# A change to a kernel

A Trainium2 kernel in raw Bass. Each change is traced through the code before it is run; then its result is given, and at the end why.

## The inputs

From the reference program:

~~~python
D_MODEL = 2048
BATCH = 1
SEQ = 256
DEPTH = 1
HEAD_DIM = 64
NSA_WIDTH = D_MODEL // 2
NSA_HEADS = NSA_WIDTH // HEAD_DIM
NSA_KV_HEADS = NSA_HEADS // 4
NSA_KV_WIDTH = NSA_KV_HEADS * HEAD_DIM
CMP_BLOCK = 32
CMP_STRIDE = 16
CMP_HIDDEN = 4 * HEAD_DIM
SEL_BLOCK = 64
SEL_TOPK = 16
WINDOW = 512
Q_BLOCK = 128
SEL_FORCE = 1.0e4
MLSTM_WIDTH = D_MODEL // 4
MLSTM_HEADS = 4
MLSTM_HEAD_DIM = MLSTM_WIDTH // MLSTM_HEADS
MLSTM_CHUNK = 64
MLSTM_CONV = 4
CONV_CHANNELS = D_MODEL // 4
CONV_WIDTH = 31
MIX_WIDTH = NSA_WIDTH + MLSTM_WIDTH + CONV_CHANNELS
IN_SPLITS = (NSA_WIDTH, NSA_KV_WIDTH, NSA_KV_WIDTH, NSA_KV_WIDTH, NSA_KV_WIDTH, NSA_KV_WIDTH, NSA_KV_WIDTH, 3 * NSA_HEADS, MLSTM_WIDTH, MLSTM_WIDTH, MLSTM_WIDTH, MLSTM_WIDTH, MLSTM_HEADS, MLSTM_HEADS, 2 * CONV_CHANNELS)
IN_WIDTH = sum(IN_SPLITS)
N_GROUPS = 4
EXPERTS_PER_GROUP = 8
N_EXPERTS = N_GROUPS * EXPERTS_PER_GROUP
EXPERT_HIDDEN = D_MODEL // 4
TOP_K_INNER = 2
MOE_BLOCK = 128
NORM_EPS = 1e-6
~~~

The reference program's inputs, by name, type and shape:

~~~text
x: float32 [1, 256, 2048]
attn_norm_g: float32 [1, 2048]
w_in: float32 [1, 2048, 5688]
cmp_pos_k: float32 [1, 32, 64]
cmp_w1_k: float32 [1, 2048, 256]
cmp_w2_k: float32 [1, 256, 64]
cmp_pos_v: float32 [1, 32, 64]
cmp_w1_v: float32 [1, 2048, 256]
cmp_w2_v: float32 [1, 256, 64]
nsa_out_g: float32 [1, 1024]
mlstm_conv_w: float32 [1, 4, 1024]
mlstm_conv_b: float32 [1, 1024]
mlstm_i_bias: float32 [1, 4]
mlstm_f_bias: float32 [1, 4]
mlstm_out_g: float32 [1, 512]
conv_w: float32 [1, 31, 512]
conv_b: float32 [1, 512]
conv_ln_g: float32 [1, 512]
conv_ln_b: float32 [1, 512]
w_out: float32 [1, 2048, 2048]
ffn_norm_g: float32 [1, 2048]
router_w_group: float32 [1, 2048, 4]
router_b_group: float32 [1, 4]
router_w_expert: float32 [1, 2048, 32]
router_b_expert: float32 [1, 4, 8]
expert_w_gate: float32 [1, 32, 2048, 512]
expert_w_up: float32 [1, 32, 2048, 512]
expert_w_down: float32 [1, 32, 512, 2048]
final_norm_g: float32 [2048]
~~~

## The kernel

This version passes the check below. Parts that the changes do not touch are left out, as marked.

~~~python
from contextlib import ExitStack
import concourse.bass as bass
import numpy as np
from concourse import mybir
F32 = mybir.dt.float32
I32 = mybir.dt.int32
ALU = mybir.AluOpType
ACT = mybir.ActivationFunctionType
AX = mybir.AxisListType.X
P = 128
T = 256
TT = T // P
D = 2048
DK = D // P
DH = 64
HEADS, GROUPS, HPG = 16, 4, 4
CMP_N, CMP_J = 15, 16
ML_H, ML_D = 4, 128
CT = 4
TAPS, ML_TAPS = 31, 4
EPS, LN_EPS = 1e-6, 1e-5
NEG = -1.0e30
E, EG, EI = 32, 4, 8
SLOTS = 64
RING = 6
# ... lines 26 to 32 stand in the diff
NV = len(STEP)
FIRST = [STEP.index((q, 0)) for q in range(len(QUADS))]
GATHER_LATE = [GROUP_ORDER[q] in ("fixed", "twin") for q in range(len(QUADS))]
TWIN_BANK = 3
TWIN = FIRST[GROUP_ORDER.index("twin")]
WIDTH_AT = [width for quad in QUADS for width in quad]
LOAD = [v - (v > TWIN) for v in range(NV)]
def ranks():
    wide, small = 1, 1 + sum(w == 64 for q in range(1, len(QUADS)) if GROUP_ORDER[q] != "twin" for w in QUADS[q])
    for s in range(NV):
        if s < STATIC:
            yield E - STATIC + s
        elif s in (TWIN, TWIN + 1):
            yield 0
        elif WIDTH_AT[s] == 64:
            yield wide
            wide += 1
        else:
            yield small
            small += 1
RANK_AT = list(ranks())
def column_of(s):
    q, i = STEP[s]
    return sum(QUADS[q][:i])
def place_of(s):
    return STEP[s][0] % 2, column_of(s)
def scatters_at(s):
    q, i = STEP[s]
    twin = STEP[TWIN][0]
    if q in (0, twin):
        return []
# ... lines 64 to 72 stand in the diff
    return [((q - 1) % 2, t, cols) for t, cols in todo]
ADDS = [(s, *g) for s in range(NV) for g in scatters_at(s)]
ADDS += [(NV, (len(QUADS) - 1) % 2, t, cols) for t in range(TT) for cols in range(2)]
EARLY = len(ADDS) - 4
ADDS[EARLY:EARLY] = [(NV - 1, (len(QUADS) - 1) % 2, t, cols) for t in range(TT) for cols in (1, 0)]
ADDS_AT = [[n for n, g in enumerate(ADDS) if g[0] == s] for s in range(NV + 1)]
NG = len(ADDS)
HELD = P - WIDTH_AT[-1]
def added_at(s):
    return len([g for g in ADDS if g[0] < s])
def split_adds(s):
    n = ADDS_AT[s]
    half = 3 if s == NV - 1 else len(n) // 2
    return n[:half], n[half:]
def filled_by(n):
    return max(s for s in range(ADDS[n][0]) if place_of(s)[0] == ADDS[n][1]) + 1
def added_by(n, cols):
    return max([m for m in range(n) if ADDS[m][3] == cols], default=-1) + 1
PAR_DMAS = 14
ROUTER_DMAS = 11
OV_PE, OV_ACT, OV_DVE = 16, 13, 5
OV_BANK = [4, 2, 4, 2]
OV_BUF = 1
WIDTH = dict(q=1024, kc=256, vc=256, ks=256, vs=256, kw=256, vw=256, gate=48, mq=512, mk=512, mv=512, mo=512,
             mi=4, mf=4, ca=512, cg=512)
COL = dict(zip(WIDTH, np.cumsum([0] + list(WIDTH.values()))[:-1].tolist()))
SMALL = WIDTH["gate"] + WIDTH["mi"] + WIDTH["mf"]
SLABS = ["cg0", "cg1", "ca0", "ca1", "mq0", "mq1", "mk0", "mk1", "small", "kc0", "vc0", "ks0", "kw0",
         "w1k", "w1v", "vs0", "q0", "q1", "q2", "q3", "vw0", "mv0", "mv1", "mo0", "mo1"]
def projection_units():
    units = []
    for n, name in enumerate(SLABS):
        part, s = (name, 0) if name in ("small", "w1k", "w1v") else (name[:-1], int(name[-1]))
        if part in ("small", "mv", "mo", "vs", "vw"):
            units += [(n, part, "rows", s, t) for t in range(TT)]
        elif part in ("w1k", "w1v"):
            if part == "w1v":
                units.append((n, part, "hidden", 0, 0))
        elif part == "q":
            if s % 2:
                units += [(n, part, "heads", s // 2, i) for i in range(HPG)]
        else:
            units += [(n, part, "columns", s, i) for i in range(2)]
    return units
UNITS = projection_units()
def units_through(slab):
    if SLABS[slab] in ("w1k", "q0", "q2"):
        slab += 1
    return max(u for u, unit in enumerate(UNITS) if unit[0] == slab) + 1
def units_before(part):
    return min(u for u, unit in enumerate(UNITS) if unit[1] == part)
def units_with(part):
    return max(u for u, unit in enumerate(UNITS) if unit[1] == part) + 1
LATE = units_before("mv")
def unit_bank(u):
    return u % 4 if u < LATE else u % 2
OUT_SLOTS = [(1, 2), (3, 4), (0, 5), (1, 2)]
OUT_DMAS = 10
OUT_ORDER = [(0, 1), (1, 1), (0, 0), (1, 0), (2, 1), (2, 0), (3, 1), (3, 0)]
CHUNK_SLOT = [3, 4, 0, 5, 1, 2]
CHUNK_DMAS = [2, 2, 2, 2, 1, 1]
CHUNK_INC = [16 * n for n in CHUNK_DMAS]
SPARE, ASIDE, RESULTS = RING, RING + 1, RING + 2
TURN = [SPARE, 3, 4, 0, 5, 1, 2]
SLOT_OF = TURN[0:5] + [RESULTS] + TURN[5:7] + [ASIDE]
SLOT_OF += [TURN[(g - 9) % 7] for g in range(9, E * CHUNKS)]
PLACED = [16 * sum(CHUNK_DMAS[h % CHUNKS] for h in range(g + 1) if SLOT_OF[h] == SLOT_OF[g]) for g in range(E * CHUNKS)]
def held_by(g):
    return max([h for h in range(g) if SLOT_OF[h] == SLOT_OF[g]], default=None)
# ... lines 142 to 154 left out
BETWEEN_ACT = {after("small", 1): ["forget_logs"], after("vc", 1): ["ln_std", "conv_silu"],
# ... lines 156 to 164 left out
def build(nc, x, attn_norm_g, w_in, cmp_pos_k, cmp_w1_k, cmp_w2_k, cmp_pos_v, cmp_w1_v, cmp_w2_v, nsa_out_g,
# ... lines 166 to 168 left out
    with ExitStack() as ctx:
# ... lines 170 to 173 left out
        PS = ctx.enter_context(nc.psum_tensor("PS", [P, 8, 512], F32))
# ... lines 175 to 180 left out
        before = sb("before", [P, P])
# ... lines 182 to 394 left out
        sw_filled = sem("sw_filled")
        sw_saved = sem("sw_saved")
        sc_filled = sem("sc_filled")
        sc_added = sem("sc_added")
# ... lines 399 to 451 left out
        def _(sp):
# ... lines 453 to 459 left out
            for n, name in enumerate(SLABS):
# ... lines 461 to 465 left out
                if name == "small":
# ... lines 467 to 623 left out
        def _(pe):
# ... lines 625 to 739 left out
            def project(u):
                n, part, kind, s, i = UNITS[u]
                pe.wait_ge(w_loaded[n % RING], slab_at[n])
                if part == "small":
# ... lines 744 to 752 left out
                for k in range(DK):
                    if kind == "rows":
                        cols = SMALL if part == "small" else 256
# ... lines 756 to 788 left out
            late, pairs = [0], [0]
            def late_step():
                u, k = LATE + late[0] // DK, late[0] % DK
# ... lines 792 to 799 left out
                late[0] += 1
            def fill(steps):
                for _ in range(min(steps, LATE_STEPS - late[0])):
# ... lines 803 to 976 left out
                w = [half.rearrange("p (j n) -> p j n", j=4)
                     for half in halves_of(CHUNK_SLOT[c] if slot is None else slot)]
                for j in range(4):
                    for u in range(2):
                        mm = pe.matmul(PS[64 * u:64 * u + width, bank, :], XG[:, part, 4 * c + j, column:column + width],
                                       w[u][:, j, :], start=(c == 0 and j == 0), stop=(c == 3 and j == 3))
                return mm
            def gate_up_small(c, part, column, slot):
                w = [half.rearrange("p (j n) -> p j n", j=4) for half in halves_of(slot)]
                for pair in (0, 2):
                    for u in range(2):
                        for j in (pair, pair + 1):
                            r = 64 * u + 32 * (j % 2)
                            mm = pe.matmul(PS[r:r + 32, 0, :], XG[:, part, 4 * c + j, column:column + 32],
                                           w[u][:, j, :],
                                           start=(c == 0 and pair == 0), stop=(c == 3 and pair == 2))
                return mm
            def hidden_turn(width=SLOTS):
                for k in range(4):
                    if width == 32:
                        mm = pe.matmul(PS[:, 1, k * P:k * P + 64], Hs[:, k * P:(k + 1) * P], fold4[:, :],
                                       start=True, stop=True)
                        continue
                    mm = pe.transpose(PS[:, 1, k * P:(k + 1) * P], Hs[:, k * P:(k + 1) * P], ident[:, :])
                return mm
            def down(c, width=SLOTS, slot=None):
                slot = CHUNK_SLOT[c] if slot is None else slot
                w = whole(slot).rearrange("p (j n) -> p j n", j=2)
                for j in range(2):
                    k = 2 * (c - 4) + j
                    for b in range(2):
                        for half in range(2):
                            mm = pe.matmul(PS[64 * half:64 * half + width, 2 + b, :], hTe[:, k, 0:width],
                                           w[:, j, half * 1024 + b * 512:half * 1024 + (b + 1) * 512],
                                           start=(k == 0), stop=(k == 3))
                return mm
            def down_small(c, slot):
                w = whole(slot).rearrange("p (j n) -> p j n", j=2)
                for j in range(2):
                    k = 2 * (c - 4) + j
                    for b in range(4):
                        mm = pe.matmul(PS[32 * b:32 * b + 32, 2, :], hTe[:, k, 0:32], w[:, j, 512 * b:512 * b + 512],
                                       start=(k == 0), stop=(k == 3))
                return mm
            turns = [0]
            def scatter(n, blocks=(0, 1)):
                at, buf, t, cols = ADDS[n]
                if 0 in blocks:
                    pe.wait_ge(y_saved_a, filled_by(n))
                    pe.wait_ge(y_saved_d, filled_by(n))
                    pe.wait_ge(sw_saved, turns[0])
                    if added_by(n, cols):
                        pe.wait_ge(sc_added, added_by(n, cols))
                rows = HELD if at == NV - 1 else P
                for b in blocks:
                    mm = pe.matmul(PS[:, 4 + 2 * cols + b, :], SW[0:rows, buf, t * P:(t + 1) * P],
                                   Y2[0:rows, buf, (2 * cols + b) * 512:(2 * cols + b + 1) * 512], start=True, stop=True)
                if 1 in blocks:
                    mm.then_inc(sc_filled, 1)
            def turn_weights(s):
                q = STEP[s][0]
                n = added_at(s + 1)
                pe.wait_ge(selw_ready, q + 1)
                if added_by(n, 1):
                    pe.wait_ge(sc_added, added_by(n, 1))
                for t in range(TT):
                    mm = pe.transpose(PS[:, 6, t * P:(t + 1) * P], selw[:, t, :], ident[:, :])
                mm.then_inc(sw_filled, 1)
                turns[0] += 1
# ... lines 1046 to 1055 stand in the diff
                pe.wait_ge(sw_saved, len(QUADS) + 1)
                pe.wait_ge(sc_added, NG - 4)
                for t in range(TT):
                    for b in range(4):
                        mm = pe.matmul(PS[:, 4 * (1 - t) + b, :], last_sw[32 * b:32 * b + 32, t * P:(t + 1) * P],
                                       last_y[32 * b:32 * b + 32, :], start=True, stop=True)
                        if b % 2:
                            mm.then_inc(sc_filled, 1)
            def chunk_here(s, c):
                g = CHUNKS * LOAD[s] + c
                pe.wait_ge(e_loaded[SLOT_OF[g]], PLACED[g] + (slot_total + [0, 0, 0])[SLOT_OF[g]])
                return SLOT_OF[g]
            def gate_ups(s, c):
                part, column = STEP[s][0] % 2, column_of(s)
                if WIDTH_AT[s] == 32:
                    mm = gate_up_small(c, part, column, chunk_here(s, c))
                else:
                    mm = gate_up(c, part, column, WIDTH_AT[s], chunk_here(s, c))
                mm.then_inc(w_used[c], 1)
            def twin_gates(c):
                q, slot = STEP[TWIN][0], chunk_here(TWIN, c)
                mm = gate_up(c, q % 2, 0, SLOTS, slot)
                if c == 3:
                    mm.then_inc(twin_gate, 1)
                gate_up(c, q % 2, SLOTS, SLOTS, slot, TWIN_BANK).then_inc(w_used[c], 1)
            def turned_hidden(s):
                ahead, behind = split_adds(s)
                for n in ahead:
                    scatter(n)
                if not ahead and behind:
                    scatter(behind[0], (0,))
                pe.wait_ge(h_saved, s + 1)
                if s:
                    pe.wait_ge(hid_ready, s)
                if s == STATIC:
                    pe.wait_ge(slots_ready, 4)
                hidden_turn(WIDTH_AT[s]).then_inc(h_turned_e, 1)
                if not ahead and behind:
                    scatter(behind[0], (1,))
                elif behind:
                    for n in behind:
                        scatter(n)
            def downs(s):
                pe.wait_ge(hid_ready, s + 1)
                if s:
                    pe.wait_ge(y_saved_a, s)
                    pe.wait_ge(y_saved_d, s)
                for c in range(4, 6):
                    if WIDTH_AT[s] == 32:
                        mm = down_small(c, chunk_here(s, c))
                    else:
                        mm = down(c, WIDTH_AT[s], chunk_here(s, c))
                    if s == NV - 1 and c == 4:
                        mm.then_inc(w_used[c], 1)
                        keep_warm(3, 2)
                    elif s != TWIN:
                        mm.then_inc(w_used[c], 1)
                    elif c == 5:
                        mm.then_inc(twin_down, 1)
            def gather_room(q):
                pe.wait_ge(sel_ready, TT * (q + 1))
                pe.wait_ge(sw_saved, q)
                if added_by(added_at(FIRST[q]), 1):
                    pe.wait_ge(sc_added, added_by(added_at(FIRST[q]), 1))
            def gather_all(q):
                gather_room(q)
                for f in range(8):
                    gather(q, f)
            def first_gate_ups(q):
# ... lines 1125 to 1169 left out
            def overflow():
                wanted = pe.value_load(blk_i[0:1, 3 * BLOCKS:3 * BLOCKS + 1], min_val=0, max_val=BLOCKS)
                with pe.If(wanted > 0):
                    with pe.Fori(0, BLOCKS) as b:
                        with pe.If(wanted > b):
                            pe.wait_ge(ov_sel, b + 1)
                            pe.wait_ge(sc_added, EARLY)
# ... lines 1177 to 1187 left out
                            for t in range(TT):
                                if t == 0:
                                    pe.wait_ge(ov_act, b * OV_ACT + 7)
                                mm = pe.transpose(PS[:, 6, t * P:(t + 1) * P], selw[:, t, 0:P], ident[:, :])
                            mm.then_inc(ov_pe, 1)
                            pe.wait_ge(ov_act, b * OV_ACT + 8)
                            for c in range(4):
                                pe.wait_ge(ov_loaded[c], b * CHUNK_INC[c] + CHUNK_INC[c])
                                mm = gate_up(c)
                            mm.then_inc(ov_pe, 1)
                            pe.wait_ge(ov_act, b * OV_ACT + 10)
                            hidden_turn().then_inc(ov_pe, 1)
                            pe.wait_ge(ov_dve, b * OV_DVE + 1)
                            for c in range(4, 6):
                                pe.wait_ge(ov_loaded[c], b * CHUNK_INC[c] + CHUNK_INC[c])
                                mm = down(c)
                            mm.then_inc(ov_pe, 1)
                            keep_warm(0, 2)
                            pe.wait_ge(ov_act, b * OV_ACT + 13)
                            for i in range(4):
                                t, cols = i // 2, i % 2
                                if i >= 2:
                                    pe.wait_ge(ov_dve, b * OV_DVE + i)
                                for c in range(2):
                                    mm = pe.matmul(PS[:, OV_BANK[i] + c, :], SW[0:SLOTS, OV_BUF, t * P:(t + 1) * P],
                                                   Y2[0:SLOTS, OV_BUF, (2 * cols + c) * 512:(2 * cols + c + 1) * 512],
                                                   start=True, stop=True)
                                mm.then_inc(ov_pe, 1)
                            pe.wait_ge(ov_end, b + 1)
                            pe.sem_inc(ov_left, 1)
                        with pe.Else():
                            keep_warm(3, 1)
                            pe.sem_inc(ov_pe, OV_PE)
            for s in range(NV):
                if s == STATIC:
                    pe.wait_ge(blocks_ready, 3)
                if s == NV - 1:
                    overflow()
                    for c in range(4):
                        gate_ups(s, c)
                        scatter(EARLY + c)
                    pe.wait_ge(h_saved, s + 1)
                    pe.wait_ge(hid_ready, s)
                    hidden_turn(32).then_inc(h_turned_e, 1)
                    downs(s)
                    continue
                if s != TWIN + 1:
                    gates_of(s)
                if s == 0:
                    keep_warm(3, 1)
                    pe.wait_ge(h_saved, 1)
                    hidden_turn().then_inc(h_turned_e, 1)
                    turn_weights(s)
                    keep_warm(3, 1)
                    downs(s)
                    continue
                if s == FIRST[1] - 1:
                    gather_room(1)
                    gather(1, 0)
                    gather(1, 1)
                    turned_hidden(s)
                    gather(1, 2)
                    gather(1, 3)
                    downs(s)
                    continue
                turned_hidden(s)
                next_gather(s)
                if s == TWIN:
                    pe.wait_ge(h_saved, s + 2)
# ... lines 1257 to 1263 stand in the diff
        def _(act):
            def load_rows(dst, src, done=par_loaded):
                act.dma_start(dst, src).then_inc(done, 16)
            def at(name, n):
                return prow[PAR[name]:PAR[name] + n, :]
            load_rows(at("attn_g", 16), attn_norm_g[0].rearrange("(r c) -> r c", c=P))
            load_rows(at("ml_g", 4), mlstm_out_g[0].rearrange("(r c) -> r c", c=P))
            load_rows(at("mconv_w", 32), mlstm_conv_w[0].rearrange("k (r c) -> (k r) c", c=P))
            act_n = [0]
            def step(ins):
                act_n[0] += 1
                ins.then_inc(act_step, 1)
                act.wait_ge(act_step, act_n[0])
            act.wait_ge(consts_ready, 1)
            step(act.activation(st[:, 2:3], EPS_C, ACT.Sqrt, bias=ZERO_C))
            load_rows(at("mconv_b", 8), mlstm_conv_b[0].rearrange("(r c) -> r c", c=P))
            load_rows(at("conv_b", 4), conv_b[0].rearrange("(r c) -> r c", c=P))
            load_rows(at("ln_g", 4), conv_ln_g[0].rearrange("(r c) -> r c", c=P))
            load_rows(at("ln_b", 4), conv_ln_b[0].rearrange("(r c) -> r c", c=P))
            load_rows(at("pos_k", 16), cmp_pos_k[0].rearrange("(r l) d -> r (l d)", l=2))
            load_rows(at("pos_v", 16), cmp_pos_v[0].rearrange("(r l) d -> r (l d)", l=2))
            load_rows(trow[0:TAP_ROWS, :], conv_w[0].rearrange("k (r c) -> (k r) c", c=P))
            for t in range(TT):
                act.wait_ge(x_loaded[t], 16)
                step(act.activation(hn[:, t, :], x1[:, t, :], ACT.Square, bias=ZERO_C, accum_out=st[:, t:t + 1]))
            act.activation(st[:, 2:4], st[:, 0:2], ACT.Sqrt, bias=EPS_C, scale=1.0 / D).then_inc(rstd_root, 1)
            load_rows(w2[:, 0, :, :], cmp_w2_k[0].rearrange("(k p) n -> p k n", p=P), w2_loaded)
            load_rows(w2[:, 1, :, :], cmp_w2_v[0].rearrange("(k p) n -> p k n", p=P), w2_loaded)
            load_rows(fi_b[:, 0:4], mlstm_i_bias[0].partition_broadcast(P), bias_loaded)
            load_rows(fi_b[:, 4:8], mlstm_f_bias[0].partition_broadcast(P), bias_loaded)
            load_rows(rout_b[:, 0:EG], router_b_group[0].partition_broadcast(P), router_loaded)
            load_rows(rout_b[:, EG:EG + E], router_b_expert[0].rearrange("g e -> (g e)").partition_broadcast(P),
                      router_loaded)
            rg = router_w_group[0].rearrange("(c p j) n -> c p j n", c=4, j=4)
            re = router_w_expert[0].rearrange("(c p j) n -> c p j n", c=4, j=4)
            load_rows(ffn_gc[:, :, :], ffn_norm_g[0].rearrange("(c p j) -> p c j", c=4, j=4), router_loaded)
            for c in range(4):
                load_rows(roww[:, 4 * c:4 * c + 4, 0:EG], rg[c], router_loaded)
                load_rows(roww[:, 4 * c:4 * c + 4, EG:EG + E], re[c], router_loaded)
            pieces = {}
            def piece(f):
                pieces[f.__name__] = f
                return f
            @piece
            def conv_silu():
                act.wait_ge(mconv_step, 8 * ML_TAPS)
                act.activation(mqk, mqk, ACT.Silu, bias=ZERO_C).then_inc(mconv_out, 1)
            @piece
            def forget_logs():
                act.wait_ge(f_in, 1)
                act.activation(ml[:, 1, :, :], ml[:, 0, :, :], ACT.Exp, bias=ZERO_C).then_inc(lf_exp, 1)
                act.wait_ge(lf_exp, 1)
                act.activation(ml[:, 2, :, :], ml[:, 1, :, :], ACT.Ln, bias=ONE_C).then_inc(lf_log, 1)
            @piece
            def ln_std():
                act.wait_ge(ln_sq, 1)
                act.activation(pT[:, 0, 0:T], PS[:, 6, 0:T], ACT.Sqrt, bias=LN_EPS_C).then_inc(ln_root, 1)
            @piece
            def conv_result():
                act.wait_ge(ln_done, 1)
                for c in range(CT):
                    act.activation(cacc[:, c, :], cacc[:, c, :], ACT.Silu, bias=par[:, PAR["ln_b"] + c:PAR["ln_b"] + c + 1],
                                   scale=par[:, PAR["ln_g"] + c:PAR["ln_g"] + c + 1]).then_inc(conv_out, 1)
            @piece
            def decays():
                act.wait_ge(gm_ready, 1)
                for h in range(ML_H):
                    act.activation(gmb[:, h, 0, :], gmb[:, h, 0, :], ACT.Exp, bias=ml[:, 7, 0, h:h + 1])\
                        .then_inc(decay_ready, 1)
# ... lines 1333 to 1365 left out
            def save_unit(u):
# ... lines 1367 to 1375 left out
                elif part == "small":
# ... lines 1377 to 1406 left out
            late = [LATE]
            def late_saves(n):
                for u in range(late[0], late[0] + n):
                    act.wait_ge(unit_done, u + 1)
                    save_unit(u).then_inc(unit_saved, 1)
                late[0] += n
# ... lines 1413 to 1521 left out
                if s == TWIN:
                    act.wait_ge(twin_down, 1)
                else:
                    act.wait_ge(w_used[5], LOAD[s] + 1)
                buf, r = place_of(s)
                if s == NV - 1:
                    act.activation(last_y[0:64, :], PS[0:64, 2, :], ACT.Copy).then_inc(y_saved_a, 1)
                    return
                if WIDTH_AT[s] == 32:
                    for b in range(2):
                        mm = act.activation(Y2[r:r + 32, buf, 512 * b:512 * b + 512], PS[32 * b:32 * b + 32, 2, :], ACT.Copy)
                    mm.then_inc(y_saved_a, 1)
                    return
                act.activation(Y2[r:r + WIDTH_AT[s], buf, 0:1024],
                               PS[0:WIDTH_AT[s], 2:4, :].rearrange("p a b -> p (a b)"), ACT.Copy).then_inc(y_saved_a, 1)
            def weights(q):
                act.wait_ge(sw_filled, q + 1)
                act.activation(SW[:, q % 2, :], PS[:, 6, 0:T], ACT.Copy).then_inc(sw_saved, 1)
            def gathered(q, steps=range(8)):
                for f in steps:
                    act.wait_ge(g_filled, 8 * q + f + 1)
                    save_gather(q, f)
            def overflow():
                act.wait_ge(blocks_ready, 3)
                wanted = act.value_load(blk_i[0:1, 3 * BLOCKS:3 * BLOCKS + 1], min_val=0, max_val=BLOCKS)
                with act.If(wanted > 0):
                    with act.Fori(0, BLOCKS) as b:
                        with act.If(wanted > b):
                            for f in range(8):
                                act.wait_ge(ov_pe, b * OV_PE + (f + 1))
                                save_overflow(f)
                            act.wait_ge(ov_pe, b * OV_PE + 9)
                            act.activation(SW[0:64, OV_BUF, :], PS[0:64, 6, 0:T], ACT.Copy).then_inc(ov_act, 1)
                            act.wait_ge(ov_pe, b * OV_PE + 10)
                            act.activation(Hs[:, :], PS[:, 0, :], ACT.Copy).then_inc(ov_act, 1)
                            act.wait_ge(ov_pe, b * OV_PE + 11)
                            act.activation(sg[:, :, :], HT[:, :, 0:SLOTS], ACT.Silu, bias=ZERO_C).then_inc(ov_act, 1)
                            act.wait_ge(ov_pe, b * OV_PE + 12)
                            for half in range(2):
                                act.activation(Y2[0:64, OV_BUF, 1024 * half:1024 * (half + 1)],
                                               PS[64 * half:64 * half + 64, 2:4, :].rearrange("p a b -> p (a b)"),
                                               ACT.Copy).then_inc(ov_act, 1)
                            act.wait_ge(ov_end, b + 1)
                            act.sem_inc(ov_left, 1)
                        with act.Else():
                            act.sem_inc(ov_act, OV_ACT)
            for s in range(NV):
                q, i = STEP[s]
                if s == NV - 1:
                    overflow()
                if s == 0:
                    gathered(0)
                if s != TWIN + 1:
                    hidden(s)
                if s == FIRST[1] - 1:
                    gathered(1, range(2))
                    gated(s)
                    gathered(1, range(2, 4))
                    result(s)
                    gathered(1, range(4, 8))
                    continue
                gated(s)
                if s == 0:
                    weights(0)
                if s == TWIN:
                    hidden(s + 1)
                last = i == len(QUADS[q]) - 1 and q + 1 < len(QUADS)
                if last and not GATHER_LATE[q]:
                    gathered(q + 1)
# ... lines 1591 to 1597 stand in the diff
                    gathered(q + 1)
            step(act.activation(st[:, 12:13], EPS_C, ACT.Sqrt, bias=ZERO_C))
            square = XG[:, :, :, :].rearrange("p a k n -> p (a k n)")
            for n in range(4):
                t, cols = n // 2, n % 2
                act.wait_ge(sc_added, NG - 3 + n)
                act.activation(square[:, 1024 * n:1024 * (n + 1)], x1[:, t, 1024 * cols:1024 * (cols + 1)], ACT.Square,
                               bias=ZERO_C, accum_out=ssq[:, t, cols:cols + 1]).then_inc(fin_ssq, 1)
                if cols == 1:
                    act.wait_ge(fin_sum, t + 1)
                    act.activation(st[:, 12 + t:13 + t], st[:, 10 + t:11 + t], ACT.Sqrt, bias=EPS_C, scale=1.0 / D)\
                        .then_inc(fin_root, 1)
        @block.vector
        def _(dve):
            dve_n = [0]
            def step(ins):
                dve_n[0] += 1
                ins.then_inc(dve_step, 1)
                dve.wait_ge(dve_step, dve_n[0])
            def col(name, i):
                return par[:, PAR[name] + i:PAR[name] + i + 1]
            dve.wait_ge(rstd_root, 1)
            step(dve.reciprocal(st[:, 4:6], st[:, 2:4]))
            dve.tensor_tensor(diag[:, 0, 0:T].rearrange("p (t n) -> p t n", t=TT),
                              ident[:, :].unsqueeze(1).broadcast_to([P, TT, P]),
                              st[:, 4:6].unsqueeze(2).broadcast_to([P, TT, P]), ALU.mult).then_inc(rstd_diag, 1)
            dve.wait_ge(par_turned, 1)
            dve.tensor_copy(par[:, :], PS[:, 0, 0:PAR_ROWS]).then_inc(par_saved, 1)
            dve.tensor_copy(taps[:, :], PS[:, 1, 0:TAP_ROWS]).then_inc(par_saved, 1)
            rstd_b = pT[:, 0, 0:T]
            dve.wait_ge(rstd_spread, 1)
            step(dve.tensor_copy(rstd_b, PS[:, 1, 0:T]))
            dve.wait_ge(par_saved, 2)
            for k in range(DK):
                dve.wait_ge(h_turned, k // 2 + 1)
                dve.scalar_tensor_tensor(out=hT[:, k, :], in0=PS[:, 2 + (k // 2) % 6, (k % 2) * T:(k % 2 + 1) * T],
                                         scalar=col("attn_g", k), in1=rstd_b, op0=ALU.mult, op1=ALU.mult)\
                    .then_inc(hT_ready, 1)
            dve.wait_ge(unit_saved, units_with("ca"))
            dve.wait_ge(consts_ready, 2)
            step(dve.tensor_tensor(cin[:, :, TAPS - 1:], cin[:, :, TAPS - 1:], cgs, ALU.mult))
            for j in range(TAPS):
                for c in range(CT):
                    src, w = cin[:, c, j:j + T], taps[:, j * CT + c:j * CT + c + 1]
                    if j == 0:
                        ins = dve.tensor_scalar(cacc[:, c, :], src, w, col("conv_b", c), ALU.mult, ALU.add)
                    else:
                        dve.wait_ge(conv_step, CT * (j - 1) + c + 1)
                        ins = dve.scalar_tensor_tensor(out=cacc[:, c, :], in0=src, scalar=w, in1=cacc[:, c, :],
                                                       op0=ALU.mult, op1=ALU.add)
                    ins.then_inc(conv_step, 1)
            def key_taps(first, last):
                for j in range(first, last):
                    for c in range(8):
                        src = m_in[:, c, j:j + T]
                        w = col("mconv_w", 8 * j + c)
                        if j == 0:
                            ins = dve.tensor_scalar(mqk[:, c, :], src, w, col("mconv_b", c), ALU.mult, ALU.add)
                        else:
                            dve.wait_ge(mconv_step, 8 * (j - 1) + c + 1)
                            ins = dve.scalar_tensor_tensor(out=mqk[:, c, :], in0=src, scalar=w, in1=mqk[:, c, :],
                                                           op0=ALU.mult, op1=ALU.add)
                        ins.then_inc(mconv_step, 1)
            dve.wait_ge(unit_saved, units_with("small"))
            dve.wait_ge(bias_loaded, 32)
            fi = gates[:, :, 48:56]
            step(dve.tensor_tensor(fi, fi, fi_b[:, :].unsqueeze(1).broadcast_to([P, TT, 8]), ALU.add))
            ig, fg = gates[:, :, 48:52], gates[:, :, 52:56]
            dve.scalar_tensor_tensor(out=ml[:, 0, :, :], in0=fg, scalar=-1.0, in1=fg, op0=ALU.mult, op1=ALU.min)\
# ... lines 1667 to 1896 left out
            def add_scattered(n):
# ... lines 1898 to 1901 left out
                dve.tensor_tensor(y, PS[:, bank:bank + 2, :].rearrange("p a b -> p (a b)"), y,
                                  ALU.add).then_inc(sc_added, 1)
# ... lines 1904 to 1980 left out
            listed(dve.tensor_scalar(own[:, 0, :], number, first, None, ALU.is_ge))
            listed(dve.scalar_tensor_tensor(out=own[:, 2, :], in0=number, scalar=end, in1=own[:, 0, :],
                                            op0=ALU.is_lt, op1=ALU.mult))
            listed(dve.tensor_scalar(own[:, 1, :], number, first, float(SLOTS), ALU.subtract, ALU.mult))
            listed(dve.tensor_scalar(own[:, 1, :], own[:, 1, :], cap, 1.0, ALU.add, ALU.add))
            listed(dve.tensor_tensor(own[:, 1, :], own[:, 1, :], own[:, 2, :], ALU.mult))
            listed(dve.tensor_scalar(own[:, 0, :], own[:, 2, :], row_id[:, :], None, ALU.mult))
            dve.wait_ge(blocks_pe, 2)
            lists = PS[:, 5, 64:64 + 3 * BLOCKS]
            dve.tensor_copy(blk_f[:, :], lists).then_inc(blocks_ready, 1)
            dve.tensor_copy(blk_i[:, 0:3 * BLOCKS], lists[0:1, :]).then_inc(blocks_ready, 1)
            step(dve.tensor_reduce(blk_n[:, :], lists[0:1, 2 * BLOCKS:3 * BLOCKS], AX, ALU.add))
            dve.tensor_copy(blk_i[:, 3 * BLOCKS:3 * BLOCKS + 1], blk_n[:, :]).then_inc(blocks_ready, 1)
            def overflow():
                dve.wait_ge(blocks_ready, 3)
                dve.wait_ge(sw_filled, len(QUADS) + 1)
                wanted = dve.value_load(blk_i[0:1, 3 * BLOCKS:3 * BLOCKS + 1], min_val=0, max_val=BLOCKS)
                with dve.If(wanted > 0):
                    with dve.Fori(0, BLOCKS) as b:
                        with dve.If(wanted > b):
                            e = dve.value_load(blk_i[0:1, bass.ds(b, 1)], min_val=0, max_val=E - 1)
                            for t in range(TT):
                                dve.scalar_tensor_tensor(out=sel[:, t, 0:SLOTS], in0=slot_id[:, :],
                                                         scalar=blk_f[:, bass.ds(b + BLOCKS, 1)],
                                                         in1=rank[:, t, bass.ds(e, 1)].broadcast_to([P, SLOTS]),
                                                         op0=ALU.add, op1=ALU.is_equal).then_inc(ov_step, 1)
                            dve.wait_ge(ov_step, b * TT + TT)
                            for t in range(TT):
                                ins = dve.tensor_tensor(selw[:, t, 0:SLOTS], sel[:, t, 0:SLOTS],
                                                        wgt[:, t, bass.ds(e, 1)].broadcast_to([P, SLOTS]), ALU.mult)
                            ins.then_inc(ov_sel, 1)
                            dve.wait_ge(ov_act, b * OV_ACT + 11)
                            dve.tensor_tensor(hTe[:, :, :], HT[:, :, SLOTS:2 * SLOTS], sg[:, :, :], ALU.mult)\
                                .then_inc(ov_dve, 1)
                            for i in range(4):
                                dve.wait_ge(ov_pe, b * OV_PE + (13 + i))
                                y = x1[:, i // 2, (i % 2) * 1024:(i % 2 + 1) * 1024]
                                dve.tensor_tensor(y, PS[:, OV_BANK[i]:OV_BANK[i] + 2, :].rearrange("p a b -> p (a b)"), y,
                                                  ALU.add).then_inc(ov_dve, 1)
                            dve.wait_ge(ov_dve, b * OV_DVE + OV_DVE)
                            dve.sem_inc(ov_end, 1)
                        with dve.Else():
                            dve.sem_inc(ov_dve, OV_DVE)
                            dve.sem_inc(ov_sel, 1)
                            dve.sem_inc(ov_step, TT)
                            dve.sem_inc(ov_end, 1)
            for s in range(NV):
                q, i = STEP[s]
                if s == NV - 1:
                    overflow()
                w, (buf, r) = WIDTH_AT[s], place_of(s)
                ahead, behind = split_adds(s)
                for n in ahead:
                    add_scattered(n)
                dve.wait_ge(silu_done, s + 1)
                up = w if w == 32 else SLOTS
                dve.tensor_tensor(hTe[:, :, 0:w], HT[:, :, up:up + w], sg[:, :, 0:w], ALU.mult).then_inc(hid_ready, 1)
                for n in behind:
                    add_scattered(n)
                if s == TWIN:
                    dve.wait_ge(twin_down, 1)
                else:
                    dve.wait_ge(w_used[5], LOAD[s] + 1)
                if s == NV - 1:
                    dve.tensor_copy(last_y[64:128, :], PS[64:128, 2, :]).then_inc(y_saved_d, 1)
                elif w == 32:
                    for b in (2, 3):
                        ins = dve.tensor_copy(Y2[r:r + 32, buf, 512 * b:512 * b + 512], PS[32 * b:32 * b + 32, 2, :])
                    ins.then_inc(y_saved_d, 1)
# ... lines 2050 to 2056 stand in the diff
                        .then_inc(selw_ready, 1)
                if i == len(QUADS[q]) - 2 and q + 1 < len(QUADS):
                    dve.wait_ge(sw_filled, q + 1)
                    select(q + 1)
                    weigh(q + 1)
            def half_sums(t):
                dve.wait_ge(fin_ssq, 2 * t + 2)
                dve.tensor_reduce(st[:, 10 + t:11 + t], ssq[:, t, 0:2], AX, ALU.add).then_inc(fin_sum, 1)
            def final_rstd(t):
                dve.wait_ge(fin_root, t + 1)
                dve.reciprocal(st[:, 14 + t:15 + t], st[:, 12 + t:13 + t]).then_inc(fin_rstd, 1)
            def final(t, cols):
                dve.wait_ge(fin_rstd, t + 1)
                y = x1[:, t, 1024 * cols:1024 * (cols + 1)]
                dve.scalar_tensor_tensor(out=y, in0=y, scalar=st[:, 14 + t:15 + t],
                                         in1=fin_g[:, 1024 * cols:1024 * (cols + 1)], op0=ALU.mult, op1=ALU.mult)\
                    .then_inc(fin_ready[2 * t + cols], 1)
            for n in range(4):
                add_scattered(NG - 4 + n)
                if n == 2:
                    half_sums(0)
            dve.wait_ge(fing_loaded, 16)
            final_rstd(0)
            final(0, 0)
            final(0, 1)
            half_sums(1)
            final_rstd(1)
            final(1, 0)
            final(1, 1)
_INS = ['x', 'attn_norm_g', 'w_in', 'cmp_pos_k', 'cmp_w1_k', 'cmp_w2_k', 'cmp_pos_v', 'cmp_w1_v', 'cmp_w2_v',
        'nsa_out_g', 'mlstm_conv_w', 'mlstm_conv_b', 'mlstm_i_bias', 'mlstm_f_bias', 'mlstm_out_g', 'conv_w',
        'conv_b', 'conv_ln_g', 'conv_ln_b', 'w_out', 'ffn_norm_g', 'router_w_group', 'router_b_group',
        'router_w_expert', 'router_b_expert', 'expert_w_gate', 'expert_w_up', 'expert_w_down', 'final_norm_g']
_OUTS = [((1, T, D), 'float32')]
def kernel(**inputs):
    import numpy as _np
    import concourse.bacc as _bacc
    from concourse import mybir as _mybir
    from concourse.bass_utils import run_bass_kernel_spmd as _run
    nc = _bacc.Bacc("TRN2", target_bir_lowering=False, num_devices=1)
    arrays, args = {}, []
    for name in _INS:
        a = _np.ascontiguousarray(inputs[name])
        arrays[f"in_{name}_dram"] = a
        args.append(nc.dram_tensor(f"in_{name}_dram", a.shape, _mybir.dt.from_np(a.dtype), kind="ExternalInput").ap())
    for i, (shape, dtype) in enumerate(_OUTS):
        dt = _mybir.dt.from_np(_np.dtype(dtype))
        args.append(nc.dram_tensor(f"out_{i}_dram", shape, dt, kind="ExternalOutput").ap())
    build(nc, *args)
    r = _run(nc, [arrays], core_ids=[0])
    got = tuple(r.results[0][f"out_{i}_dram"] for i in range(len(_OUTS)))
    return got[0]
~~~

## The check

Each version is built for the chip and then run in the instruction-level simulator with its race detector on. The run must end, and the outputs must be finite and agree with the reference within bounds. A version can fail by a data race, a semaphore race, a deadlock, NaN or inf, wrong values, a read of memory that it has not written, or a refusal by the build. The simulator fills memory that was never written with NaN and refuses most reads of bytes that still belong to an earlier tile. The race detector takes semaphore waits and drains, with what follows from them, as order. Queue order serves between TensorE's matmuls and transposes, except in the row-tile case below; on another engine it does not order a compute instruction's write after an earlier compute instruction's read, whatever the distance. It also counts as data races, when nothing orders them, two engines on one PSUM bank and 32-partition quadrant, reads included; two matmuls from different row tiles of one tiling mode into one bank and quadrant; and two Pool instructions in which different Q7 cores both read or both write the same 16 partitions, the cores being counted from each operand's start partition. A wait on an engine's compute instruction covers its earlier compute instructions. Most reads of SBUF or PSUM bytes last written under another tensor's name are refused, padding included.

## Change 1, to the kernel above

~~~diff
--- before.py
+++ after.py
@@ -26,7 +26,7 @@
 CHUNKS = 6
 BLOCKS = 9
 KINDS = {"fixed": [64, 64], "twin": [64, 64], "pair": [64, 64], "mixed": [64, 32, 32], "small": [32] * 4}
-GROUP_ORDER = ["fixed", "small", "mixed", "twin", "mixed", "mixed", "mixed", "mixed", "mixed", "mixed", "small"]
+GROUP_ORDER = ["fixed", "small", "mixed", "twin", "small", "mixed", "mixed", "mixed", "mixed", "mixed", "mixed"]
 QUADS = [KINDS[kind] for kind in GROUP_ORDER]
 STATIC = 2
 STEP = [(q, i) for q, quad in enumerate(QUADS) for i in range(len(quad))]
@@ -64,9 +64,9 @@
     if q == twin + 1:
         put_off = [(q % 2, t, cols) for t in range(TT) for cols in (1, 0)]
         late = [((q - 1) % 2, t, cols) for t in range(TT) for cols in (1, 0)]
-        return [put_off, late[0:2], late[2:4]][i]
+        return [put_off, late[0:2], late[2:4], []][i]
     if q == len(QUADS) - 1:
-        ahead = [((0, 1), (0, 0)), ((1, 1),), ((1, 0),), ()][i]
+        ahead = [((0, 1), (0, 0)), ((1, 1), (1, 0)), ()][i]
         return [((q - 1) % 2, t, cols) for t, cols in ahead]
     todo = {2: [((0, 1), (0, 0)), ((1, 1), (1, 0))], 3: [((0, 1), (0, 0)), ((1, 1),), ((1, 0),)],
             4: [((0, 1),), ((1, 1),), ((0, 0),), ((1, 0),)]}[len(QUADS[q])][i]
@@ -1046,10 +1046,11 @@
             def turn_last_weights():
                 pe.wait_ge(selw_ready, len(QUADS) + 1)
                 pe.wait_ge(sw_saved, len(QUADS))
-                pe.wait_ge(sc_added, added_by(added_at(NV - 2), 1))
+                pe.wait_ge(sc_added, added_by(added_at(NV - 1), 1))
                 for t in range(TT):
                     mm = pe.transpose(PS[:, 6, t * P:(t + 1) * P], selw[:, t, :], ident[:, :])
                 mm.then_inc(sw_filled, 1)
+                turns[0] += 1
             def scatter_last():
                 pe.wait_ge(y_saved_a, NV)
                 pe.wait_ge(y_saved_d, NV)
@@ -1257,7 +1258,7 @@
                 downs(s)
                 if STEP[s][1] == 0:
                     turn_weights(s)
-                if s == NV - 3:
+                if s == NV - 2:
                     turn_last_weights()
             scatter_last()
         @block.scalar
@@ -1591,7 +1592,7 @@
                 result(s)
                 if i == 0 and q:
                     weights(q)
-                if s == NV - 3:
+                if s == NV - 2:
                     act.wait_ge(sw_filled, len(QUADS) + 1)
                     act.activation(last_sw, PS[:, 6, 0:T], ACT.Copy).then_inc(sw_saved, 1)
                 if last and GATHER_LATE[q]:
@@ -2050,7 +2051,7 @@
                 else:
                     dve.tensor_copy(Y2[r:r + w, buf, 1024:2048],
                                     PS[64:64 + w, 2:4, :].rearrange("p a b -> p (a b)")).then_inc(y_saved_d, 1)
-                if s == NV - 4:
+                if s == NV - 3:
                     dve.wait_ge(sw_filled, len(QUADS))
                     dve.tensor_copy(selw[:, :, 0:HELD].rearrange("p t (a n) -> p t a n", n=32),
                                     selw[:, :, HELD:P].unsqueeze(2).broadcast_to([P, TT, HELD // 32, 32]))\
~~~

### Trace

1. The diff, hunk by hunk.
- `GROUP_ORDER`: one `small` group moves from q=10 to q=4. This moves `STEP`, `FIRST`, `WIDTH_AT`, `RANK_AT`, and the Y2/SW buffers by visit.
- `scatters_at`: a fourth, empty entry for q=4, and three entries instead of four for the last group. Touches `ADDS`, `sc_filled`, `sc_added`, banks 4-7.
- `turn_last_weights`: waits on `added_at(NV - 1)` and adds `turns[0] += 1`. Bank 6, `sw_filled`, `sw_saved`.
- PE calls it at NV-2, not NV-3.
- ACT saves `last_sw` at NV-2.
- DVE spreads `selw` at NV-3, not NV-4.

2. Schedule. Sizes are 2,4,3,2,4,3,3,3,3,3,3, so NV=33 as before. `FIRST` = 0,2,6,9,11,15,18,21,24,27,30 and TWIN=9. The last group is [64,32,32] at visits 30,31,32, columns 0,64,96. `HELD = P - WIDTH_AT[-1]` stays 96, which equals the last column, so rows 0..95 are the earlier two experts and 96..127 the last.

3. Do the ranks still cover every expert? Seven `mixed` groups remain, so 64-wide visits outside fixed and twin take ranks 1..7, and `small` starts at 8. The 32-wide visits number 4+4+14=22, giving ranks 8..29. Static takes 30 and 31, twin 0. That is 32 distinct ranks, and each rank keeps its old width. `LOAD` still runs to 31.

4. The scatter list. q=1 and q=2 give 4 each, q=3 none, q=4 8, q=5..9 20, q=10 4, total 40. Then four early and four final: NG=48, EARLY=40. Without the extra `[]`, i=3 at s=14 would index past the list; with it s=14 has no adds. For the last group s=30 holds adds 36 (t0, cols 1) and 37 (t0, cols 0), s=31 holds 38 (t1, cols 1) and 39 (t1, cols 0), s=32 the early 40..43. All (t, cols) pairs of q=9, buffer 1, appear once.

5. Group 4 after the twin. At s=11 `put_off` reads buffer 0 for q=2, while visit 11 will write Y2 buffer 0 rows 0..31. Can that write overtake? `result(11)` waits for `w_used[5]`, whose matmul is issued after all four scatters on PE, and a wait on that instruction covers its predecessors. `weights(4)` writes SW buffer 0 after `sw_filled` 5, also later on PE. `filled_by` is 9 for these adds. The late pairs at s=12 and 13 use buffer 1 with `filled_by` = 11, which covers both twin results. Buffer 1 is next written at s=15, after them. No overlap remains.

6. Group 4 to 5. `select(5)` runs on DVE at i=2, s=13, after `sw_filled` 5 from `turn_weights(11)`. ACT's `gathered(5)` comes at s=14 between `gated` and `result`. `gather_room(5)` needs adds below s=15 only, all issued by DVE no later than s=13. At s=14, `turned_hidden` sees two empty lists and skips both branches. At s=15 the scatter waits for 15 saved results; visit 14 provides the fifteenth. This cannot hang on those counts.

7. A 32-wide first visit at s=11 after a late gather. Its gates go through `first_gate_ups`, left out. `gate_ups(s, c)` as printed chooses by `WIDTH_AT`. Group 1 is also small after a `GATHER_LATE` group: PE prints gathers 0..3 and ACT saves 4..7, so the remaining ones also fall in the left-out path. The printed lines show no width fixed at 64 there. The deciding lines are left out.

8. The spread of `selw`. DVE at s=30 waits `sw_filled >= 11`, given by `turn_weights(30)`, the eleventh turn. That turn had waited `selw_ready` 11, so it orders both the old PE read and the earlier DVE write before this copy. The source is columns 96..127 and the destination 0..95, so they are disjoint. The increment makes `selw_ready` 12. PE's wait for 12 is at s=31, after `downs(31)`. DVE needs only `downs(30)` and `turn_weights(30)`, both earlier: no cycle.

9. Bank 6 at `turn_last_weights`. Its last scatter is add 38, cols 1, at s=31. `added_by(added_at(32), 1)` = 39, so the DVE read of add 38 is complete. The old argument, NV-2, would have stopped at add 36, giving 37. `sw_saved >= 11` comes from `weights(10)` after `result(30)`. PE then increments `sw_filled` to 12, and ACT, after `result(31)`, waits 12 and saves `last_sw`, making `sw_saved` 12.

10. Early scatters at s=32. Add 40 writes banks 6 and 7. Is `last_sw` still being read from bank 6? `turns[0]` counts eleven turns, and the new line makes twelve, so `scatter` waits `sw_saved >= 12`. Its SW rows 0..95 come from `weights(10)`. Y2 rows 0..63 are visit 30 and 64..95 visit 31; `filled_by` = 32. Add 42 waits for `sc_added` 41. DVE does three ahead and one behind, and `downs(32)` comes after all four on PE.

11. Overflow at s=32. PE waits `ov_sel` and `sc_added >= EARLY`; DVE's branch waits `sw_filled` 12, not `sw_saved` 12. Could an overflow gather write bank 6 while ACT reads it for `last_sw`? Previously ACT's save at visit 30 preceded `hidden(31)`, on which PE depended; now no printed wait supplies that order. The gather lines are left out, and it matters only when `wanted > 0`. With one 128-slot expert, seven 64-slot, 22 of 32 and two of 64, the branch may well be empty. It stays a possible race only.

12. The end. `scatter_last` waits `sw_saved` 12, 33 saved results and `sc_added` 44. All four `last_sw` row blocks hold columns 96..127, matching `last_y`'s four output blocks on banks 4-7 and 0-3. Its four increments at `b % 2` per two t give adds 44..47.

13. Weighing. The counts, buffers and waits of the moved group agree. The riskiest new access is the early scatter into bank 6 behind `last_sw`, closed by `turns[0] += 1`, which raises the `sw_saved` wait to 12. Doubt remains over the overflow gather and the left-out `first_gate_ups`. The forecast is a pass, with a data race as the likeliest alternative.

Verdict before the run: it passes the check (chance of passing: 80 in 100).

### Result

The version passed the check.

## Why change 1 passed

A near version failed with a data race:

~~~text
PsumBankConflict: PSUM bank conflict (core 0): PE WRITE(PS) and the earlier Activation READ(PS) both use PSUM bank 6, partitions 0-31, and nothing orders them: the earlier instruction is Activation instruction #457 and engine PE is only synchronized with Activation instructions through #456.
Prior Instruction I-7332 : ACT Activation wait:S[sw_filled]>=12 out=[dt.float32@ro_set:[[768, 128], [1, 256]]] in=[dt.float32@PS_set+3072:[[4096, 128], [1, 256]], 0, 1, 0] func=ActivationFunctionType.Copy  update:S[sw_saved]++1
[cut]
~~~

From that version to this one:

~~~diff
--- before.py
+++ after.py
@@ -1051,4 +1051,5 @@
                     mm = pe.transpose(PS[:, 6, t * P:(t + 1) * P], selw[:, t, :], ident[:, :])
                 mm.then_inc(sw_filled, 1)
+                turns[0] += 1
             def scatter_last():
                 pe.wait_ge(y_saved_a, NV)
~~~

The place where this change could most easily break is the early scatter at visit 32. The save `act.activation(last_sw, PS[:, 6, 0:T], ACT.Copy)` now comes after `result(31)`. PE waits for `h_saved` 33 only after adds 40 to 43, so `hidden(32)` cannot protect add 40, which writes banks 6 and 7.

In the earlier schedule the save at visit 30 came before `hidden(31)`, and PE waited for that through `h_saved` before the last visit.

The added `turns[0] += 1` replaces that protection. Eleven `turn_weights` calls plus one make 12, so `pe.wait_ge(sw_saved, turns[0])` covers the save's own increment. `weights(10)` brings the semaphore only to 11.

The near version lacks exactly this line. Its message names bank 6 and the Activation read that waits for `sw_filled` 12 and increments `sw_saved`. PE is synchronized only through #456, one instruction short of #457. This fits add 40's `y_saved_a` wait for 32, which reaches `result(31)`. The PE write is cut from the message; it is likely the first matmul of add 40.

The deciding rule is the check's: two engines on one PSUM bank and quadrant need an order, reads included. The Trainium skill's PSUM page says such a collision is a real hardware error.

The trace in hindsight. The forecast was right. Step 10 decided it: eleven turns plus one give a `sw_saved` wait of 12, ahead of add 40 into bank 6. The recount gives NV 33, NG 48, EARLY 40, waits of 39 for `turn_last_weights` and 41 for add 42, and 32 distinct ranks, 0 to 31.

Step 7 rested on the left-out `first_gate_ups`; the pass settles it for the simulated run. Step 11 rested on left-out gather lines. The passing version still has no printed wait ordering an overflow gather behind the `last_sw` save. Whether the gather uses bank 6 is not printed, and whether the run entered that branch is not shown, so this doubt stays open.

To carry over. When a PSUM read by one engine is moved to a later visit, check that the next write of that bank is still ordered behind that read, by a wait for its own increment or for something that follows from its completion. Where the wait value is a counter kept while building, count every extra save into it.
